# A change to a kernel

A Trainium2 kernel in raw Bass. Each change is traced through the code before it is run; then its result is given, and at the end why.

## The inputs

From the reference program:

~~~python
D_MODEL = 1024
BATCH = 1
SEQ = 256
DEPTH = 2
N_EVEN = (DEPTH + 1) // 2
N_ODD = DEPTH // 2
D_PLE = 256
D_FF = 2816
EPS = 1e-6
N_NORMS = 5
NEG_BIG = -1e30
F_MIN = 1e-6
LB_MAX = 0.999
A_HEADS = 8
A_HEAD_DIM = 64
A_WIDTH = A_HEADS * A_HEAD_DIM
A_CHUNK = 128
B_HEADS = 4
B_KEY_DIM = 128
B_VAL_DIM = 128
B_KW = B_HEADS * B_KEY_DIM
B_VW = B_HEADS * B_VAL_DIM
B_CHUNK = 64
EVEN_IN = 2 * A_WIDTH + 2 * B_KW + 2 * B_VW
EVEN_OUT = A_WIDTH + B_VW
C_HEADS = 8
C_NOPE = 128
C_ROPE = 64
C_V = 128
C_QK = C_NOPE + C_ROPE
Q_LORA = 384
KV_LORA = 256
ODD_IN = Q_LORA + KV_LORA + C_ROPE
ATTN_BLOCK = 128
ROPE_THETA = 10000.0
ATTN_SCALE = C_QK ** -0.5
DEPTH_2 = 1
ATTN_HEADS = 6
ATTN_HEAD_DIM = 64
ATTN_WIDTH = ATTN_HEADS * ATTN_HEAD_DIM
MOBA_BLOCK = 256
MOBA_TOPK = 3
MOBA_QUERY_CHUNK = 64
SSD_HEADS = 6
SSD_HEAD_DIM = 64
SSD_WIDTH = SSD_HEADS * SSD_HEAD_DIM
SSD_GROUPS = 2
SSD_STATE = 128
SSD_CONV = 4
SSD_CHUNK = 128
XBC_WIDTH = SSD_WIDTH + 2 * SSD_GROUPS * SSD_STATE
def setup_inputs(seed=0):
    out = dict(first_inputs(seed))
    for name, value in second_inputs(seed + 1).items():
        if name != "x":
            out[name + "_2"] = value
    return out
def setup_inputs(seed=0):
    import zlib
    import numpy as np
    out = dict(_drawn_inputs(seed))
    spreads = {}
    factors = {'gmlp_v_norm': 8.0,
     'gmlp_b_s': 8.0,
     'hgrn_out_norm': 8.0,
     'mla_q_a_norm': 8.0,
     'mla_kv_a_norm': 8.0,
     'mla_q_norm': 8.0,
     'mla_k_norm': 8.0,
     'conv_b_2': 7.12,
     'd_skip_2': 23.657,
     'ssd_norm_2': 15.111,
     'norm_ffn_2': 2.918,
     'norm_mix_2': 3.086,
     'dt_bias_2': 2.812,
     'a_log_2': 3.428,
     'pool_scale_2': 8.0}
    for name, (base, spread) in spreads.items():
        noise = np.random.default_rng([zlib.crc32(name.encode()), seed]).standard_normal(out[name].shape)
        drawn = base * np.exp(spread * noise) if base else spread * noise
        out[name] = __import__('jax').numpy.asarray(drawn.astype(out[name].dtype))
    for name, factor in factors.items():
        out[name] = (out[name] * factor).astype(out[name].dtype)
    return out
~~~

## The kernel

This version passes the check below. Parts that the changes do not touch are left out, as marked.

~~~python
import math
from contextlib import ExitStack
import concourse.bass as bass
from concourse import mybir
class Steps:
    def __init__(self, sem, names, calls=1):
        self.sem, self.names, self.calls, self.said = sem, names, calls, 0
    def after(self, name, call=0):
        return call * len(self.names) + self.names.index(name) + 1
    def done(self, instruction, name, call=0):
        self.said += 1
        assert self.said == self.after(name, call), (name, self.names[(self.said - 1) % len(self.names)])
        instruction.then_inc(self.sem, 1)
def build_block(nc, io, out):
    f32, f32r, i32 = mybir.dt.float32, mybir.dt.float32r, mybir.dt.int32
    ALU, ACT, AX = mybir.AluOpType, mybir.ActivationFunctionType, mybir.AxisListType
    P = 128
    T, D = io["x"].shape[1:]
    TT = T // P
    KT = D // P
    FF = io["ffn_w_gate"].shape[3]
    HC = 256
    NCH = FF // HC
    EPS = 1e-6
    assert T == 256 and D == 1024 and FF % HC == 0
    SLOT = 2048
    RING = 3
    FFN_SLOTS = 3 * NCH
# ... lines 29 to 31 left out
    for name in PLAN:
        base.append(total)
# ... lines 34 to 37 left out
    for name in PLAN:
        call_base.append([])
        bank_base.append([])
        for c, n in enumerate(FEATURES_OF[name]):
            call_base[-1].append(calls_so_far)
            bank_base[-1].append(banks_so_far)
# ... lines 44 to 48 left out
    with ExitStack() as stack:
        def sb(name, shape, dt=f32):
            return stack.enter_context(nc.sbuf_tensor(name, shape, dt))
        def sem(name):
            return stack.enter_context(nc.semaphore(name))
        SPARE = 10240
        SUM1, SUM2, SUM3, HIGH1, HIGH2, HIGH3 = (1536 + SLOT * i for i in range(6))
        MIX = 1536 + 6 * SLOT
# ... lines 57 to 62 stand in the diff
        x = sb("x_rows", [P, TT, D])
        xn = sb("xn", [P, TT, D])
        hth = sb("hth", [P, KT, T], f32r)
# ... lines 66 to 68 left out
        prod_h = sb("prod_h", [P, 2, T], f32r)
        prod_l = sb("prod_l", [P, 2, T], f32r)
# ... lines 71 to 77 left out
        ones = sb("ones", [P, P])
        mean_sq = sb("mean_sq", [P, TT])
        rstd = sb("rstd", [P, TT])
        minus_half = sb("minus_half", [P, 16])
# ... lines 82 to 90 stand in the diff
        ssd_gain = sb("ssd_gain", [P, 384])
        pool_gain = sb("pool_gain", [P, 256])
        dt_bias = sb("dt_bias", [P, 6])
# ... lines 94 to 102 left out
        arena = sb("arena", [P, 20552])
        ps = stack.enter_context(nc.psum_tensor("ps", [P, 8, 512], f32))
        def bank(b, w=512):
            return ps[:, b, 0:w]
# ... lines 107 to 112 left out
        weights_used = sem("weights_used")
# ... lines 114 to 120 left out
        cols_ready = sem("cols_ready")
# ... lines 122 to 127 left out
        turned = sem("turned")
# ... lines 129 to 134 left out
        prod_ready = sem("prod_ready")
        prod_turned = sem("prod_turned")
        blocks_ready = sem("blocks_ready")
        blocks_out = sem("blocks_out")
        blocks_moved = sem("blocks_moved")
        prod_high = sem("prod_high")
        prod_low = sem("prod_low")
        gain_loaded = sem("gain_loaded")
        stored = sem("stored")
        lb_steps = sem("lb_steps")
        sum_loaded = [sem(f"sum_loaded{j}") for j in range(2)]
        sum_ready, sum_high, sum_low = sem("sum_ready"), sem("sum_high"), sem("sum_low")
# ... lines 147 to 153 stand in the diff
            def __init__(self, s):
                self.sem, self.n = s, 0
            def __call__(self, eng, instruction):
# ... lines 157 to 159 left out
        act_link, dve_link, pool_link = Chain(act_chain), Chain(dve_chain), Chain(pool_chain)
# ... lines 161 to 171 left out
        for s, name in enumerate(PLAN):
# ... lines 173 to 175 left out
                    width[base[s] + j] = 3 * 384
            if name == "hybrid":
                for j in range(2):
# ... lines 179 to 194 stand in the diff
        summed = [base[s] + PLACE["sum", g] for s, name in enumerate(PLAN) if name == "ffn" for g in PAIRS]
        spare = {base[s] + u: u for s in range(1, len(PLAN)) if PLAN[s - 1] == "ple" for u in range(2)}
# ... lines 197 to 202 left out
        def split_high(act, n):
# ... lines 204 to 209 left out
            if n in summed:
                act.wait_ge(last_sum_ready, summed.index(n) + 1)
# ... lines 212 to 217 left out
        def split_low(dve, n):
            if n < 2:
                for j, (ready, done) in enumerate(((first_high, first_low), (high_ready, split_ready))):
                    dve.wait_ge(ready, n + 1)
                    nc.vector.tensor_tensor(first_part(wl, n, j), first_part(raw, n, j), first_part(wh, n, j).bitcast(f32),
                                            ALU.subtract).then_inc(done, 1)
                return
            dve.wait_ge(high_ready, n + 1)
            nc.vector.tensor_tensor(low_of(n)[:, 0:width[n]], raw[:, n % RING, 0:width[n]],
                                    high_of(n)[:, 0:width[n]].bitcast(f32), ALU.subtract)\
              .then_inc(split_ready, 1)
        class Ahead:
            def __init__(self, split):
                self.split, self.n = split, 0
            def through(self, eng, n):
                while self.n <= min(n, total - 1):
                    self.split(eng, self.n)
                    self.n += 1
            def before(self, eng, n):
                self.through(eng, n + RING - 1)
        act_ahead, dve_ahead = Ahead(split_high), Ahead(split_low)
# ... lines 239 to 263 left out
        def project_out(pe, s, c, n, by_halves=True, rest=None, order=(0, 1, 2, 3)):
            for j in range(4):
# ... lines 266 to 270 left out
                for i, (kk, half, tt) in enumerate(pieces):
# ... lines 272 to 276 left out
                    if j == 1 and i == 3 and rest is not None:
                        rest()
                m.then_inc(weights_used, 1)
        def load_square(sp, n, w, order=(0, 1, 2, 3)):
            v = w.rearrange("(k p) n -> p k n", p=P)
            for s, b in enumerate(order):
# ... lines 283 to 289 left out
        def rows_product(pe, n, outs, first_of=None, halfway=None, after_k=None):
            for half in range(2):
                take_slot(pe, n + half)
                for kk in range(4):
                    if first_of is not None and kk % 2 == 0:
# ... lines 295 to 298 left out
                    if after_k is not None:
                        after_k(4 * half + kk)
                if half == 0 and halfway is not None:
                    halfway()
        def columns_product(pe, n, outs, w, first_of=None, halfway=None):
            for half in range(2):
                take_slot(pe, n + half)
                for kk in range(4):
                    if first_of is not None and kk % 2 == 0:
                        turned_by(pe, first_of, 0, 2 * half + kk // 2 + 1)
                    for j, o in enumerate(outs):
                        m = by_columns(o, 4 * half + kk, n + half, kk, w, j * P, half + kk == 0, half + kk == 4)
                m.then_inc(weights_used, 1)
                if half == 0 and halfway is not None:
# ... lines 313 to 325 left out
        def turn_act(act, s, c, n_k, gain=None, banks=(0, 1, 2, 3), dst=None, part=None, order=(0, 1, 2, 3)):
            dst = hth if dst is None else dst
            for i in range(*(part or (0, (n_k + 1) // 2))):
                b = order[i]
                act.wait_ge(turned, bank_base[s][c] + i + 1)
                for k in range(2 * b, min(2 * b + 2, n_k)):
                    o = (k % 2) * T
                    g = 1.0 if gain is None else cols[:, gain + k:gain + k + 1]
                    m = nc.scalar.activation(dst[:, k, :], ps[:, banks[b], o:o + T], ACT.Copy, scale=g)
                m.then_inc(cols_high, 1)
        def turn_dve(dve, s, c, n_k, gain=None, banks=(0, 1, 2, 3), dst=None, dst_h=None, part=None, order=(0, 1, 2, 3)):
            dst = htl if dst is None else dst
            dst_h = hth if dst_h is None else dst_h
            for i in range(*(part or (0, (n_k + 1) // 2))):
                b = order[i]
                dve.wait_ge(cols_high, bank_base[s][c] + i + 1)
                for k in range(2 * b, min(2 * b + 2, n_k)):
                    o = (k % 2) * T
                    g = 1.0 if gain is None else cols[:, gain + k:gain + k + 1]
                    m = nc.vector.scalar_tensor_tensor(out=dst[:, k, :], in0=ps[:, banks[b], o:o + T], scalar=g,
                                                       in1=dst_h[:, k, :].bitcast(f32), op0=ALU.mult, op1=ALU.subtract)
# ... lines 347 to 366 left out
        def tile_dve(dve, s, tt, u, gain):
            for k in range(4 * u, 4 * u + 4):
# ... lines 369 to 372 left out
                m = nc.vector.scalar_tensor_tensor(out=htl[:, k, tt * P:(tt + 1) * P], in0=tile_turned(tt, u, k),
                                                   scalar=cols[:, gain + k:gain + k + 1], in1=hth[:, k, tt * P:(tt + 1) * P].bitcast(f32),
                                                   op0=ALU.mult, op1=ALU.subtract)
# ... lines 376 to 403 left out
        def half_tile_dve(dve, s, tt, u, gain):
# ... lines 405 to 408 left out
            for k in range(4 * u, 4 * u + 4):
                m = nc.vector.scalar_tensor_tensor(out=htl[:, k, tt * P:(tt + 1) * P], in0=ps[:, 2 * tt + u, (k % 4) * P:(k % 4 + 1) * P],
                                                   scalar=cols[:, gain + k:gain + k + 1], in1=hth[:, k, tt * P:(tt + 1) * P].bitcast(f32),
                                                   op0=ALU.mult, op1=ALU.subtract)
            m.then_inc(cols_low, 1)
        def norm_act(act, s, gain, banks=(0, 1, 2, 3)):
# ... lines 415 to 420 left out
            elif PLAN[s] == "hybrid":
# ... lines 422 to 424 left out
            elif gain is not None:
# ... lines 426 to 452 left out
        def norm_dve(dve, s, gain, banks=(0, 1, 2, 3)):
# ... lines 454 to 459 left out
            elif PLAN[s] == "hybrid":
# ... lines 461 to 477 left out
        def rms_row_pe(pe, r, b):
            pe.wait_ge(r_steps, 3 * r + 1)
            for tt in range(TT):
                m = nc.tensor.matmul(ps[:, b, tt * P:(tt + 1) * P], ones[:, :], r_diag[:, tt, :], start=True, stop=True)
# ... lines 482 to 500 left out
        def ffn_load(sp, n, f, w_gate, w_up, w_down):
# ... lines 502 to 507 left out
            def down(slot, k0):
                v = raw_view(slot, 2, D)
                return [(v[:, j:j + 1, :], d[:, k0 + j:k0 + j + 1, :]) for j in range(2)]
            def load_far(sp, q, c):
                if q > 0:
                    sp.wait_ge(sums_used, 3 * q)
                for half, at in ((0, SUM1), (1, SUM3)):
                    v = arena[:, at:at + SLOT].rearrange("p (k n) -> p k n", k=4)
# ... lines 516 to 518 left out
            for i, (kind, c) in enumerate(ORDER):
                j = n + i
                if kind in ("a", "b"):
                    pieces = gate_up(raw_view(j, 4, 2 * HC), "ab".index(kind), c * HC)
                elif kind == "d":
                    pieces = down(j, 2 * c)
                elif kind == "b11":
                    pieces = gate_up(raw_view(j, 4, 2 * HC), 0, c * HC)
                elif kind == "b21":
                    pieces = gate_up(raw_view(j, 4, 2 * HC), 1, c * HC)
                elif kind == "b22":
# ... lines 530 to 534 left out
                elif kind != "sum":
                    if j == 2:
                        sp.wait_ge(raw_loaded[0], 32)
                    load_slot(sp, j, pieces)
                for q, g in enumerate(PAIRS):
# ... lines 540 to 546 stand in the diff
            return (1, 2) if c - 2 in PAIRS else (0, 1)
        def far(c):
            return c - 1 in PAIRS
        def mixed(j):
            return arena[:, MIX + 512 * j:MIX + 512 * (j + 1)].rearrange("p (k t) -> p k t", k=4)
        near_1, far_1 = (xn[:, t, 512:1024] for t in range(2))
        far_0 = arena[:, FAR_ROWS:FAR_ROWS + 2 * HC]
        diag = arena[:, R_DIAG:R_DIAG + TT * P].rearrange("p (t n) -> p t n", t=TT)
        def product_rows(c, tt):
            if far(c):
                return (far_0, far_1)[tt]
            if c in PAIRS:
                return (bank(0), near_1)[tt]
            return bank(gate_banks(c)[tt])
        def row_scale(c, tt):
            return 1.0 if far(c) or (c in PAIRS and tt == 1) else rstd[:, tt:tt + 1]
# ... lines 563 to 569 stand in the diff
            def gate_up(place, k, banks=(0, 1)):
                m = by_rows([bank(b) for b in banks], k, place, k % 4, 2 * HC, k == 0, k == KT - 1)
                if k % 4 == 3:
                    m.then_inc(weights_used, 1)
            def down(c, halfway=None):
                first, last, place = c == 0, c == NCH - 1, n + PLACE["d", c]
                h, l = (last_h, last_l) if last else product_home(c)
                pe.wait_ge(prod_low, f * NCH + TURN.index(c) + 1)
                take_slot(pe, place)
                pieces = [(kk, tt, half) for kk in range(2) for tt in range(TT) for half in range(2)]
                if last:
                    pieces.sort(key=lambda v: (v[1], v[2]) if s == FINAL else v[2])
                for i, (kk, tt, half) in enumerate(pieces):
                    at = kk * D + half * 512
                    m = product(bank(4 + 2 * tt + half), h[:, tt, kk * P:(kk + 1) * P], l[:, tt, kk * P:(kk + 1) * P],
                                wh[:, place % RING, at:at + 512], wl[:, place % RING, at:at + 512],
                                first and kk == 0, last and kk == 1)
                    if last and s == FINAL and i in (3, 5):
                        m.then_inc(final_ready, 1)
                    elif last and i == 3:
                        m.then_inc(half_ready, 1)
                    if halfway is not None and i == 3:
                        halfway()
                m.then_inc(weights_used, 1)
            def turn_product(b=2):
                for tt in range(TT):
                    for kk in range(2):
                        at = tt * HC + kk * P
                        m = nc.tensor.transpose(ps[:, b, at:at + P], prod[:, tt, kk * P:(kk + 1) * P], ident[:, :])
                m.then_inc(prod_turned, 1)
# ... lines 600 to 603 left out
            def first_by_features(pe):
# ... lines 605 to 626 left out
                for b in range(4):
# ... lines 628 to 631 left out
                    elif b in (0, 2) or s == 0:
# ... lines 633 to 639 left out
            def first_by_tiles(pe):
                for tt in range(TT):
# ... lines 642 to 653 left out
                            m.then_inc(weights_used, 1)
                    if tt == 0:
# ... lines 656 to 673 stand in the diff
                    w = slice(kk * 512, (kk + 1) * 512)
                    m = product(bank(b), rows_h(kk), rows_l(kk), w_h[:, w], w_l[:, w], first and kk == 0, last and kk == 3, not first)
# ... lines 676 to 682 left out
            def of_slot(kind, c):
                p = n + PLACE[kind, c]
                take_slot(pe, p)
                return wh[:, p % RING, :], wl[:, p % RING, :]
            def of_sum(high, low):
                return arena_r[:, high:high + SLOT], arena_r[:, low:low + SLOT]
# ... lines 689 to 694 stand in the diff
                pe.wait_ge(prod_ready, f * NCH + TURN.index(c - 1) + 1)
                quarter(0, *near[0], *of_slot("b11", c), True, True).then_inc(weights_used, 1)
# ... lines 697 to 699 left out
                quarter(0, *near[1], *of_slot("b21", c), False, True).then_inc(weights_used, 1)
                pe.wait_ge(sum_low, 3 * q + 3)
# ... lines 702 to 732 stand in the diff
                if s + 1 in ple_of:
# ... lines 734 to 745 stand in the diff
                for tt in tiles or product_tiles(c):
                    if far(c):
                        act.wait_ge(combined, 5 * pair_of(c - 1) + (4, 3)[tt])
                    elif c in PAIRS:
                        act.wait_ge(prod_ready, f * NCH + TURN.index(c))
                        if tt == 1:
                            act.wait_ge(combined, 5 * pair_of(c) + 5)
                    else:
                        act.wait_ge(weights_used, n + PLACE["b", c] + 1)
                    nc.scalar.activation(silu_g[:, tt, :], product_rows(c, tt)[:, 0:HC], ACT.Silu, scale=row_scale(c, tt)).then_inc(silu_ready, 1)
# ... lines 756 to 780 stand in the diff
                act.wait_ge(mix_ready, f + 1)
                nc.scalar.activation(arena_r[:, MIX_HIGH:MIX_HIGH + 4 * 512], arena[:, MIX:MIX + 4 * 512], ACT.Copy)
                v = arena_r[:, MIX_HIGH + 4 * 512:MIX_HIGH + 5 * 512].rearrange("p (k t) -> p k t", k=4)
                nc.scalar.activation(v, rows_turned[:, 4:KT, P:T], ACT.Copy).then_inc(mix_high, 1)
            def sum_high_of(c, j, high, at):
                act.wait_ge(sum_ready, 3 * pair_of(c) + j)
                nc.scalar.activation(arena_r[:, high:high + SLOT], arena[:, at:at + SLOT], ACT.Copy).then_inc(sum_high, 1)
            def evict(c, j):
                if j == 0:
                    act.wait_ge(weights_used, n + PLACE["b11", c] + 1)
# ... lines 791 to 794 left out
            def through(kind, c):
                act_ahead.through(act, n + PLACE[kind, c])
# ... lines 797 to 803 left out
            if s == 0:
                act.wait_ge(cols_turned, 2)
                nc.scalar.activation(cols[:, MIX2:ROWS_A], ps[:, 5, MIX2:ROWS_A], ACT.Copy).then_inc(cols_ready, 1)
                nc.scalar.activation(conv_cols[:, :], ps[:, 5, P:P + ROWS_B], ACT.Copy).then_inc(cols_ready, 1)
# ... lines 808 to 873 stand in the diff
        def ffn_dve(dve, n, s, f):
            def multiply(c):
                for i, tt in enumerate(product_tiles(c)):
                    dve.wait_ge(silu_ready, TT * (f * NCH + TURN.index(c)) + i + 1)
                    m = nc.vector.scalar_tensor_tensor(out=prod[:, tt, :], in0=product_rows(c, tt)[:, HC:2 * HC], scalar=row_scale(c, tt),
                                                       in1=silu_g[:, tt, :], op0=ALU.mult, op1=ALU.mult)
# ... lines 880 to 893 stand in the diff
                                        high[:, :, :].bitcast(f32), ALU.subtract).then_inc(prod_low, 1)
            def pair_of(c):
                return len(PAIRS) * f + PAIRS.index(c)
            def row_diagonals():
                rms(dve, s)
                for tt in range(TT):
                    m = nc.vector.tensor_scalar(diag[:, tt, :], ident[:, :], rstd[:, tt:tt + 1], None, ALU.mult)
                m.then_inc(mix_diag, 1)
            def turned_rows():
                dve_link(dve, nc.vector.tensor_tensor(rows_turned, hth[:, :, :].bitcast(f32), htl[:, :, :].bitcast(f32), ALU.add))
# ... lines 904 to 910 stand in the diff
                dve_link(dve, nc.vector.tensor_tensor(mixed(1), mixed(0), a11, ALU.subtract))
                nc.vector.tensor_tensor(mixed(3), mixed(1), a12, ALU.add).then_inc(mix_ready, 1)
            def mix_low_parts():
                dve.wait_ge(mix_high, f + 1)
                nc.vector.tensor_tensor(arena_r[:, MIX:MIX + 4 * 512], arena[:, MIX:MIX + 4 * 512],
                                        arena_r[:, MIX_HIGH:MIX_HIGH + 4 * 512].bitcast(f32), ALU.subtract)
                at = MIX_HIGH + 4 * 512
                nc.vector.tensor_tensor(arena_r[:, MIX + 4 * 512:MIX + 5 * 512].rearrange("p (k t) -> p k t", k=4), rows_turned[:, 4:KT, P:T],
                                        arena_r[:, at:at + 512].bitcast(f32).rearrange("p (k t) -> p k t", k=4), ALU.subtract).then_inc(mix_low, 1)
            def raw_of(kind, c):
                p = n + PLACE[kind, c]
                dve.wait_ge(raw_loaded[p % RING], 32 * loads_through(p))
                return raw[:, p % RING, :]
            def sum_of(at):
                return arena[:, at:at + SLOT]
            def far_sum(c):
                q = pair_of(c)
                for loaded in sum_loaded:
                    dve.wait_ge(loaded, 32 * (q + 1))
                nc.vector.tensor_tensor(sum_of(SUM3), sum_of(SUM3), sum_of(SUM1), ALU.add).then_inc(sum_ready, 1)
            def near_sums(c):
                q = pair_of(c)
                w = raw_of("b11", c)
                dve.wait_ge(sum_ready, 3 * q + 1)
                dve.wait_ge(mix_low, f + 1)
                nc.vector.tensor_tensor(sum_of(SUM1), sum_of(SUM1), w, ALU.add).then_inc(sum_ready, 1)
                nc.vector.tensor_tensor(sum_of(SUM2), sum_of(SUM3), w, ALU.add).then_inc(sum_ready, 1)
            def last_sum(c):
                p = n + PLACE["sum", c]
                dve.wait_ge(split_ready, p - RING + 1)
                dve.wait_ge(sum_ready, 3 * pair_of(c) + 3)
                nc.vector.tensor_tensor(raw[:, p % RING, :], sum_of(SUM2), raw_of("b21", c), ALU.add).then_inc(last_sum_ready, 1)
            def sum_low_of(c, j, high, at):
                dve.wait_ge(sum_high, 3 * pair_of(c) + j)
                if j == 1:
                    dve.wait_ge(sum_ready, 3 * pair_of(c) + 3)
                if j == 3:
                    dve.wait_ge(last_sum_ready, pair_of(c) + 1)
                nc.vector.tensor_tensor(arena_r[:, at:at + SLOT], arena[:, at:at + SLOT], arena_r[:, high:high + SLOT].bitcast(f32),
                                        ALU.subtract).then_inc(sum_low, 1)
            def combine(c, j):
                q = 5 * pair_of(c)
                if j == 0:
                    dve.wait_ge(evicted, 2 * pair_of(c) + 2)
                    m = nc.vector.tensor_tensor(far_1, far_1, bank(3), ALU.subtract)
                elif j == 1:
                    dve.wait_ge(sums_used, 3 * pair_of(c) + 3)
                    m = nc.vector.tensor_tensor(near_1, near_1, bank(1), ALU.add)
                elif j == 2:
                    dve.wait_ge(combined, q + 2)
                    m = nc.vector.tensor_tensor(far_1, far_1, near_1, ALU.subtract)
                elif j == 3:
                    dve.wait_ge(weights_used, n + PLACE["b22", c] + 1)
                    m = nc.vector.tensor_tensor(far_0, bank(2), near_1, ALU.subtract)
                else:
                    dve.wait_ge(weights_used, n + PLACE["sum", c] + 1)
                    m = nc.vector.tensor_tensor(near_1, near_1, bank(3), ALU.add)
                m.then_inc(combined, 1)
            def through(kind, c):
                dve_ahead.through(dve, n + PLACE[kind, c])
# ... lines 971 to 976 left out
            if s == 0:
                dve.wait_ge(cols_ready, 3)
                nc.vector.tensor_tensor(lb[:, 0, :], cols[:, LB:LB + 4], cols[:, LB:LB + 4], ALU.subtract).then_inc(lb_steps, 1)
            multiply(0)
            row_diagonals()
            if s == 0:
                dve.wait_ge(lb_steps, 2)
                dve_link(dve, nc.vector.reciprocal(lb[:, 2, :], lb[:, 1, :]))
                dve_link(dve, nc.vector.tensor_tensor(lb[:, 2, :], lb[:, 2, :], lb[:, 1, :], ALU.mult))
# ... lines 986 to 1007 stand in the diff
                    combine(c, 2)
                    combine(c, 3)
                    multiply(c + 1)
# ... lines 1011 to 1053 stand in the diff
                turn_dve(dve, s + 1, 0, 2, dst=p_low, dst_h=p_high, banks=(3,))
            if s != FINAL:
                add_result(dve, s, 0.5 if f < 4 else 1.0)
        rows_turned = arena[:, SUM2:SUM2 + KT * T].rearrange("p (k t) -> p k t", k=KT)
# ... lines 1058 to 1060 left out
        last_h, last_l = hth[:, KT - 2:KT, :], htl[:, KT - 2:KT, :]
# ... lines 1062 to 1068 left out
        final_sq = arena[:, 1536:1536 + TT * D].rearrange("p (t n) -> p t n", t=TT)
        last_sq = arena[:, 4096:4097]
# ... lines 1071 to 1077 left out
        p_rows = arena[:, 0:TT * HC].rearrange("p (t n) -> p t n", t=TT)
        ple_sq = arena[:, 1536:1536 + TT * D].rearrange("p (t n) -> p t n", t=TT)
        gained = arena[:, 5120:5120 + TT * D].rearrange("p (t n) -> p t n", t=TT)
        ple_ms = arena[:, 4096:4096 + 2 * TT]
        ple_warm = arena[:, 4104:4105]
        ple_rs = arena[:, 4100:4100 + TT]
        gain_row = arena[:, 512:512 + D]
# ... lines 1085 to 1095 left out
        def ple_pe(pe, s, l):
# ... lines 1097 to 1101 left out
            for tt in range(TT):
                for kk in range(2):
                    for half in range(2):
                        c = kk * D + half * 512
                        m = product(bank(2 * tt + half), p_high[:, kk, tt * P:(tt + 1) * P], p_low[:, kk, tt * P:(tt + 1) * P],
# ... lines 1107 to 1123 left out
            for tt in range(TT):
                for j in (2, 3):
# ... lines 1126 to 1129 left out
                    for i, (kk, half) in enumerate(pieces):
# ... lines 1131 to 1145 left out
        def ple_act(act, s, l):
# ... lines 1147 to 1151 left out
            nc.scalar.activation(ple_warm, ones[:, 0:1], ACT.Sigmoid)
# ... lines 1153 to 1231 left out
        class Arena:
            def __init__(self):
                self.at = 0
            def __call__(self, n, pattern=None, **sizes):
                v = arena[:, self.at:self.at + n]
                self.at += n
                assert self.at <= arena.shape[1], self.at
                return v.rearrange(pattern, **sizes) if pattern else v
        def repeated(v, axis, n):
            v = v.unsqueeze(axis)
            return v.broadcast_to([n if i == axis else d for i, d in enumerate(v.shape)])
# ... lines 1243 to 1292 left out
        def even_load(sp, s):
            n, w = base[s], io["even_w_in"][0]
            for j, c0 in enumerate((1536, 1024, 2048, 512, 0, 2560)):
# ... lines 1296 to 1302 left out
        def even_pe(pe, s):
# ... lines 1304 to 1410 left out
            for j in range(1, 4):
# ... lines 1412 to 1416 left out
                for i, (kk, half, tt) in enumerate(pieces):
# ... lines 1418 to 1478 left out
        def even_pool(pool, s):
# ... lines 1480 to 1493 left out
            for l, w in enumerate(LEVELS):
# ... lines 1495 to 1508 left out
        def even_dve(dve, s):
# ... lines 1510 to 1516 left out
            EV_DVE.done(nc.vector.tensor_tensor(e_f, ps[:, 4:8, 0:T], repeated(r_row[:, :], 1, H), ALU.mult), "f")
# ... lines 1518 to 1529 left out
            mid = repeated(b8[:, :, SB // 2 - 1], 2, SB)
            EV_DVE.done(nc.vector.tensor_tensor(flat(e_mid).rearrange("p (c s) -> p c s", s=SB), b8, mid, ALU.subtract), "diff_mid")
            def halves(l):
                w = LEVELS[l]
                b, z = (flat(v).rearrange("p (c r s) -> p c r s", r=2, s=w // 2) for v in (e_b, e_z[l]))
                return b, z, repeated(b[:, :, 0, w // 2 - 1], 2, w // 2)
            for l in range(len(LEVELS)):
# ... lines 1537 to 1539 left out
                nc.vector.tensor_tensor(z[:, :, 0, :], boundary, b[:, :, 0, :], ALU.subtract)
                EV_DVE.done(nc.vector.tensor_tensor(z[:, :, 1, :], b[:, :, 1, :], boundary, ALU.subtract), f"diff{l}")
            b64 = flat(e_b).rearrange("p (c s) -> p c s", s=BC)
            EV_DVE.done(nc.vector.tensor_tensor(flat(e_last).rearrange("p (c s) -> p c s", s=BC), repeated(lasts, 2, BC), b64,
                                                ALU.subtract), "diff_last")
# ... lines 1545 to 1560 left out
            dve_link(dve, nc.vector.tensor_tensor(e_qn, ps[:, 0:4, 0:T], repeated(r_row[:, :], 1, H), ALU.mult))
# ... lines 1562 to 1565 left out
            def kept(j):
# ... lines 1567 to 1569 left out
                EV_DVE.done(nc.vector.copy_predicated(o, repeated(e_masks[:, level, :].bitcast(i32), 1, 4),
# ... lines 1571 to 2435 left out
        def hybrid_act(act, s):
# ... lines 2437 to 2486 left out
            def row_high(j):
                act.wait_ge(HA_PE.sem, HA_PE.after(f"rows_turned{j}"))
# ... lines 2489 to 2529 left out
        def hybrid_dve(dve, s):
# ... lines 2531 to 2629 left out
            def low(k, n_k, src):
                return nc.vector.tensor_tensor(htl[:, k:k + n_k, :].rearrange("p k t -> p (k t)"), src,
                                               hth[:, k:k + n_k, :].bitcast(f32).rearrange("p k t -> p (k t)"), ALU.subtract)
# ... lines 2633 to 2712 left out
        def load_rows(q, which):
            for dst, at, v in which:
                q.dma_start(dst[at:at + v.shape[0], :], v).then_inc(gains_rows_loaded if v is PARAM_ROWS[0][2] else rows_loaded, 16)
# ... lines 2716 to 2742 left out
        def final_act(act):
            for tt, o, at, name in ((0, slice(0, D), mean_sq[:, 0:1], "0"), (1, slice(0, HD), mean_sq[:, 1:2], "1a"),
                                    (1, slice(HD, D), last_sq, "1b")):
                act.wait_ge(FIN_DVE.sem, FIN_DVE.after("sum" + name))
# ... lines 2747 to 2784 left out
        def _(pool):
# ... lines 2786 to 2792 left out
            nc.gpsimd.memset(ones[:, :], 1.0).then_inc(consts_ready, 1)
# ... lines 2794 to 2807 left out
        def _(act):
            load_rows(act, PARAM_ROWS)
            act.wait_ge(cols_turned, 1)
            nc.scalar.activation(cols[:, 0:MIX2], ps[:, 7, 0:MIX2], ACT.Copy).then_inc(cols_ready, 1)
            act.wait_ge(cols_ready, 1)
# ... lines 2813 to 2829 left out
        def _(dve):
            dve.wait_ge(cols_ready, 1)
# ... lines 2832 to 2883 left out
~~~

## The check

Each version is built for the chip and then run in the instruction-level simulator with its race detector on. The run must end, and the outputs must be finite and agree with the reference within bounds. A version can fail by a data race, a semaphore race, a deadlock, NaN or inf, wrong values, a read of memory that it has not written, or a refusal by the build. The simulator fills memory that was never written with NaN and refuses most reads of bytes that still belong to an earlier tile.

## Change 1, to the kernel above

~~~diff
--- before.py
+++ after.py
@@ -57,6 +57,7 @@
         MIX_HIGH = MIX + 5 * 4 * P
         FAR_ROWS = MIX_HIGH + 5 * 4 * P
         R_DIAG = FAR_ROWS + 2 * HC
+        MOVED = R_DIAG + TT * P
         raw = sb("raw", [P, RING, SLOT])
         wh = sb("wh", [P, RING, SLOT], f32r)
         wl = sb("wl", [P, RING, SLOT], f32r)
@@ -82,9 +83,8 @@
         p_high = sb("p_high", [P, 2, T], f32r)
         p_low = sb("p_low", [P, 2, T], f32r)
         prod_blocks = xn[:, 0, 0:512]
-        bounce = nc.dram_tensor("bounce", [P, 512], f32).ap()
+        bounce = [nc.dram_tensor(f"bounce{j}", [P, 512], f32).ap() for j in range(2)]
         prod_moved = xn[:, 1, 0:512]
-        moved_tiles = prod_moved.rearrange("p (q g t) -> p g q t", q=4, g=4)
         vnorm = sb("vnorm", [P, 512])
         onorm = sb("onorm", [P, 128])
         qk_norm = sb("qk_norm", [P, 2, 64])
@@ -147,7 +147,7 @@
         last_sum_ready = sem("last_sum_ready")
         sums_used = sem("sums_used")
         mix_diag, mix_row, mix_ready = sem("mix_diag"), sem("mix_row"), sem("mix_ready")
-        mix_high, mix_low = sem("mix_high"), sem("mix_low")
+        mix_taken, mix_high, mix_low = sem("mix_taken"), sem("mix_high"), sem("mix_low")
         evicted, combined = sem("evicted"), sem("combined")
         act_chain, dve_chain, pool_chain = sem("act_chain"), sem("dve_chain"), sem("pool_chain")
         class Chain:
@@ -179,16 +179,18 @@
                     width[base[s] + 2 + j] = 4 * 384
                     width[base[s] + 4 + j] = 4 * 262
         PAIRS = (5,)
-        ORDER = [("a", 0), ("b", 0), ("a", 1), ("b", 1), ("d", 0)]
-        waiting, c = [1], 2
-        while c < NCH - 1:
+        ORDER, waiting, c = [], [], 0
+        while c < NCH:
             if c in PAIRS:
                 ORDER += [("b11", c), ("b21", c), ("b22", c), ("d", waiting.pop(0)), ("sum", c)]
-                waiting, c = [c + 1, c], c + 2
+                waiting, c = waiting + [c + 1, c], c + 2
             else:
-                ORDER += [("a", c), ("b", c)] + [("d", w) for w in waiting]
-                waiting, c = [c], c + 1
-        ORDER += [("a", c), ("b", c)] + [("d", w) for w in waiting] + [("d", c)]
+                ORDER += [("a", c), ("b", c)]
+                if len(waiting) > 1:
+                    ORDER.append(("d", waiting.pop(0)))
+                waiting, c = waiting + [c], c + 1
+        LAST_DOWN = [ORDER[-1][1]] + waiting
+        ORDER += [("d", w) for w in waiting]
         assert len(ORDER) == FFN_SLOTS
         PLACE = {what: i for i, what in enumerate(ORDER)}
         TURN = [c for kind, c in ORDER if kind == "d"]
@@ -540,7 +542,7 @@
                     if i == PAIR_LOADS[g]:
                         sp.wait_ge(weights_used, n + 2)
                         load_far(sp, len(PAIRS) * f + q, g)
-        PAIR_LOADS = {g: (7 if q == 0 else PLACE["d", PAIRS[0]]) for q, g in enumerate(PAIRS)}
+        PAIR_LOADS = {g: max(6, PLACE["a", g - 1]) for g in PAIRS}
         def gate_banks(c):
             if c == 1:
                 return (2, 3)
@@ -563,7 +565,11 @@
         def product_tiles(c):
             return (1, 0) if far(c) else (0, 1)
         def product_home(c):
-            return (p_high, p_low) if far(c) else (prod_h, prod_l)
+            return (p_high, p_low) if TURN.index(c) % 2 else (prod_h, prod_l)
+        def moved_home(c):
+            return arena[:, MOVED:MOVED + 512] if TURN.index(c) % 2 else prod_moved
+        def moved_tiles(c):
+            return moved_home(c).rearrange("p (q g t) -> p g q t", q=4, g=4)
         def prod_tiles(v):
             return v[:, :, :].rearrange("p t (k q m) -> p (t k) q m", k=2, q=4)
         def ffn_pe(pe, n, s, f):
@@ -656,18 +662,20 @@
                         turn_tile(pe, s, 1, 0)
                         turn_tile(pe, s, 1, 1)
             def plain(c, between=None):
+                if c - 2 in PAIRS:
+                    pe.wait_ge(combined, 5 * (len(PAIRS) * f + PAIRS.index(c - 2)) + 4)
+                elif c > 1:
+                    pe.wait_ge(prod_ready, f * NCH + TURN.index(0 if c == 2 else c - 1) + 1)
                 for half, kind in enumerate("ab"):
                     take_slot(pe, n + PLACE[kind, c])
                     for kk in range(4):
                         gate_up(n + PLACE[kind, c], 4 * half + kk, gate_banks(c))
                     if half == 0 and between is not None:
                         between()
-            def turn_first():
-                pe.wait_ge(prod_ready, f * NCH + 1)
-                turn_product(0)
+            def spread_rstd():
                 pe.wait_ge(mix_diag, f + 1)
                 for tt in range(TT):
-                    m = nc.tensor.matmul(ps[:, 1, tt * P:(tt + 1) * P], ones[:, :], diag[:, tt, :], start=True, stop=True)
+                    m = nc.tensor.matmul(ps[:, 7, tt * P:(tt + 1) * P], ones[:, :], diag[:, tt, :], start=True, stop=True)
                 m.then_inc(mix_row, 1)
             def quarter(b, rows_h, rows_l, w_h, w_l, first, last):
                 for kk in range(4):
@@ -689,6 +697,7 @@
             def pair(c):
                 q = len(PAIRS) * f + PAIRS.index(c)
                 near = [of_tile(v, 0, 0) for v in (hth, htl)], [of_tile(v, 0, 1) for v in (hth, htl)]
+                pe.wait_ge(prod_ready, f * NCH + TURN.index(c - 1))
                 pe.wait_ge(mix_low, f + 1)
                 pe.wait_ge(sum_low, 3 * q + 1)
                 quarter(3, *of_mix(2), *of_sum(HIGH3, SUM3), True, True).then_inc(sums_used, 1)
@@ -702,31 +711,27 @@
                 quarter(1, *of_mix(1), *of_sum(HIGH2, SUM2), True, True).then_inc(sums_used, 1)
                 pe.wait_ge(evicted, 2 * q + 2)
                 quarter(2, *of_mix(3), *of_slot("b22", c), False, True).then_inc(weights_used, 1)
-                down(c - 1)
+                down(ORDER[PLACE["b22", c] + 1][1])
                 pe.wait_ge(combined, 5 * q + 1)
                 quarter(3, *of_mix(4), *of_slot("sum", c), False, True).then_inc(weights_used, 1)
-                pe.wait_ge(combined, 5 * q + 4)
             if after_ple(s):
                 first_by_tiles(pe)
             else:
                 first_by_features(pe)
-            plain(1, turn_first)
-            if s == 0:
-                pe.wait_ge(cols_ready, 3)
-            down(0)
-            pe.wait_ge(prod_ready, f * NCH + 2)
-            pe.wait_ge(mix_ready, f + 1)
-            waiting, c = [1], 2
+            plain(1, spread_rstd)
+            c = 2
             while c < NCH - 1:
                 if c in PAIRS:
                     pair(c)
-                    waiting, c = [c + 1, c], c + 2
+                    c += 2
                 else:
                     plain(c)
-                    for w in waiting:
-                        down(w)
-                    pe.wait_ge(prod_ready, f * NCH + TURN.index(c) + 1)
-                    waiting, c = [c], c + 1
+                    if c == 2:
+                        pe.wait_ge(mix_taken, f + 1)
+                        if s == 0:
+                            pe.wait_ge(cols_ready, 3)
+                    down(ORDER[PLACE["b", c] + 1][1])
+                    c += 1
             def turn_last():
                 pe.wait_ge(prod_ready, (f + 1) * NCH)
                 turn_product()
@@ -734,12 +739,10 @@
                     pe.wait_ge(p_loaded, 16 * (ple_of[s + 1] + 1))
                     turn_bank(0, 2, p_rows, 3)
             plain(NCH - 1)
-            if len(waiting) == 1:
-                down(waiting[0], turn_last)
-            else:
-                down(waiting[0])
-                turn_last()
-                down(waiting[1])
+            for w in LAST_DOWN[:-2]:
+                down(w)
+            turn_last()
+            down(LAST_DOWN[-2])
             down(NCH - 1)
         def ffn_act(act, n, s, f):
             def silu(c, tiles=None):
@@ -756,25 +759,25 @@
             def pair_of(c):
                 return len(PAIRS) * f + PAIRS.index(c)
             def moves(c):
-                return f * (NCH - 2) + TURN.index(c)
+                return f * (NCH - 1) + TURN.index(c) + 1
             def move_out(c):
                 act.wait_ge(blocks_ready, moves(c))
-                act.dma_start(bounce, prod_blocks).then_inc(blocks_out, 16)
+                act.dma_start(bounce[TURN.index(c) % 2], prod_blocks).then_inc(blocks_out, 16)
             def move_in(c):
                 act.wait_ge(blocks_out, 16 * moves(c))
                 if TURN.index(c) > 1:
-                    act.wait_ge(prod_low, f * NCH + TURN.index(c))
-                act.dma_start(prod_moved.rearrange("p (q c) -> p q c", q=4),
-                              bounce.rearrange("(q n) (r c) -> (n r) q c", q=4, r=4)).then_inc(blocks_moved, 16)
+                    act.wait_ge(prod_low, f * NCH + TURN.index(c) - 1)
+                act.dma_start(moved_home(c).rearrange("p (q c) -> p q c", q=4),
+                              bounce[TURN.index(c) % 2].rearrange("(q n) (r c) -> (n r) q c", q=4, r=4)).then_inc(blocks_moved, 16)
             def moved(c):
                 act.wait_ge(blocks_moved, 16 * moves(c))
             def high(c):
                 moved(c)
-                if not far(c) and PLACE["d", c] > 4:
-                    act.wait_ge(weights_used, n + max(PLACE["d", w] for w in TURN[:TURN.index(c)] if not far(w)) + 1)
-                nc.scalar.activation(prod_tiles(product_home(c)[0]), moved_tiles, ACT.Copy).then_inc(prod_high, 1)
+                if TURN.index(c) > 1:
+                    act.wait_ge(weights_used, n + PLACE["d", TURN[TURN.index(c) - 2]] + 1)
+                nc.scalar.activation(prod_tiles(product_home(c)[0]), moved_tiles(c), ACT.Copy).then_inc(prod_high, 1)
             def high_turned(i, b, to):
-                act.wait_ge(prod_turned, 2 * f + i)
+                act.wait_ge(prod_turned, f + i)
                 nc.scalar.activation(to[:, :, :], bank(b).rearrange("p (t k) -> p t k", t=TT), ACT.Copy)\
                   .then_inc(prod_high, 1)
             def mix_high_parts():
@@ -808,66 +811,62 @@
                 act.wait_ge(lb_steps, 1)
                 nc.scalar.activation(lb[:, 1, :], lb[:, 0, :], ACT.Exp).then_inc(lb_steps, 1)
             rms(act, s)
+            def next_of(c):
+                return TURN[TURN.index(c) + 1]
             silu(0)
-            through("d", 0)
-            high_turned(1, 0, prod_h)
+            act_ahead.through(act, n + 4)
+            move_out(0)
             act_ahead.through(act, n + 5)
+            move_in(0)
             silu(1)
             act_ahead.through(act, n + 6)
             move_out(1)
-            mix_high_parts()
+            if PAIRS:
+                mix_high_parts()
+            high(0)
             move_in(1)
-            act_ahead.through(act, n + 7)
-            high(1)
-            late, c = None, 2
+            c = 2
             while c < NCH - 1:
                 if c in PAIRS:
+                    k = ORDER[PLACE["b22", c] + 1][1]
                     evict(c, 0)
-                    high(c - 1)
-                    through("d", c - 1)
+                    high(next_of(k))
+                    through("d", k)
                     evict(c, 1)
                     through("sum", c)
                     silu(c + 1)
                     act_ahead.through(act, n + PLACE["sum", c] + 1)
                     move_out(c + 1)
-                    silu(c, (0,))
+                    silu(c)
                     move_in(c + 1)
                     act_ahead.through(act, n + PLACE["sum", c] + 2)
-                    silu(c, (1,))
+                    move_out(c)
                     act_ahead.through(act, n + PLACE["sum", c] + 3)
-                    high(c + 1)
-                    move_out(c)
-                    act_ahead.through(act, n + PLACE["sum", c] + 4)
                     move_in(c)
-                    late, c = c, c + 2
+                    c += 2
                     continue
-                pair_next = c + 1 in PAIRS
-                if pair_next:
+                k = ORDER[PLACE["b", c] + 1][1]
+                if c + 1 in PAIRS:
                     sum_high_of(c + 1, 1, HIGH3, SUM3)
-                    through("b11", c + 1)
+                act_ahead.through(act, n + PLACE["a", c] + 3)
+                if c + 1 in PAIRS:
                     sum_high_of(c + 1, 2, HIGH1, SUM1)
                     sum_high_of(c + 1, 3, HIGH2, SUM2)
-                elif late is None:
-                    through("a", c + 1)
+                high(next_of(k))
                 silu(c)
-                if late is not None:
-                    high(late)
-                    through("a", c + 1)
-                    late = None
-                through(*(("b21", c + 1) if pair_next else ("b", c + 1)))
+                act_ahead.through(act, n + PLACE["b", c] + 3)
                 move_out(c)
-                if pair_next:
-                    through("b22", c + 1)
+                act_ahead.through(act, n + PLACE["d", k] + 3)
                 move_in(c)
-                if not pair_next:
-                    through("d", c)
-                    high(c)
                 c += 1
+            act_ahead.through(act, n + PLACE["a", c] + 3)
+            high(LAST_DOWN[1])
             silu(c)
-            if late is not None:
-                high(late)
+            for k, after in zip(LAST_DOWN, LAST_DOWN[2:-1]):
+                act_ahead.through(act, n + PLACE["d", k] + 2)
+                high(after)
             act_ahead.through(act, n + FFN_SLOTS)
-            high_turned(2, 2, last_h)
+            high_turned(1, 2, last_h)
             if s + 1 in ple_of:
                 turn_act(act, s + 1, 0, 2, dst=p_high, banks=(3,))
             act_ahead.before(act, n + FFN_SLOTS - 1)
@@ -880,14 +879,14 @@
                 m.then_inc(prod_ready, 1)
             def turn_blocks(c):
                 dve.wait_ge(prod_ready, f * NCH + TURN.index(c) + 1)
-                if TURN.index(c) > 1:
-                    dve.wait_ge(blocks_out, 16 * (f * (NCH - 2) + TURN.index(c) - 1))
+                if TURN.index(c) > 0:
+                    dve.wait_ge(blocks_out, 16 * (f * (NCH - 1) + TURN.index(c)))
                 nc.vector.transpose(prod_blocks.rearrange("p (r g t) -> p g r t", r=4, g=4),
                                     prod[:, :, :].rearrange("p t (k n r) -> p (t k) r n", k=2, r=4)).then_inc(blocks_ready, 1)
             def low(c):
                 h, l = product_home(c)
                 dve.wait_ge(prod_high, f * NCH + TURN.index(c) + 1)
-                nc.vector.tensor_tensor(prod_tiles(l), moved_tiles, prod_tiles(h).bitcast(f32), ALU.subtract).then_inc(prod_low, 1)
+                nc.vector.tensor_tensor(prod_tiles(l), moved_tiles(c), prod_tiles(h).bitcast(f32), ALU.subtract).then_inc(prod_low, 1)
             def low_turned(c, b, to, high):
                 dve.wait_ge(prod_high, c + (f * NCH + 1))
                 nc.vector.tensor_tensor(to[:, :, :], bank(b).rearrange("p (t k) -> p t k", t=TT),
@@ -904,7 +903,10 @@
             def mix_rows():
                 v = rows_turned
                 dve.wait_ge(mix_row, f + 1)
-                dve_link(dve, nc.vector.tensor_tensor(v, v, repeated(bank(1, T), 1, KT), ALU.mult))
+                nc.vector.tensor_tensor(v, v, repeated(bank(7, T), 1, KT), ALU.mult).then_inc(mix_taken, 1)
+            def mix():
+                v = rows_turned
+                dve.wait_ge(mix_taken, f + 1)
                 a11, a12, a21, a22 = (v[:, 4 * half:4 * half + 4, tt * P:(tt + 1) * P] for tt in range(TT) for half in range(2))
                 nc.vector.tensor_tensor(mixed(2), a11, a21, ALU.subtract)
                 dve_link(dve, nc.vector.tensor_tensor(mixed(0), a21, a22, ALU.subtract))
@@ -986,22 +988,25 @@
                 dve_link(dve, nc.vector.tensor_tensor(lb[:, 0, :], lb[:, 2, :], lb[:, 2, :], ALU.subtract))
                 dve_link(dve, nc.vector.tensor_scalar(lb[:, 0, :], lb[:, 0, :], 0.0, 0.999, ALU.max, ALU.min))
                 dve_link(dve, nc.vector.tensor_scalar(lb[:, 1, :], lb[:, 0, :], -1.0, 1.0, ALU.mult, ALU.add))
+            def next_of(c):
+                return TURN[TURN.index(c) + 1]
+            turn_blocks(0)
             dve_ahead.through(dve, n + 4)
             turned_rows()
-            low_turned(0, 0, prod_l, prod_h)
+            mix_rows()
             dve_ahead.through(dve, n + 5)
-            mix_rows()
+            mix()
             multiply(1)
             turn_blocks(1)
-            far_sum(PAIRS[0])
             dve_ahead.through(dve, n + 6)
             mix_low_parts()
-            dve_ahead.through(dve, n + 7)
-            low(1)
-            late, c = None, 2
+            low(0)
+            c = 2
             while c < NCH - 1:
                 if c in PAIRS:
-                    through("d", c - 1)
+                    k = ORDER[PLACE["b22", c] + 1][1]
+                    low(next_of(k))
+                    through("d", k)
                     combine(c, 0)
                     through("sum", c)
                     combine(c, 1)
@@ -1011,43 +1016,34 @@
                     turn_blocks(c + 1)
                     dve_ahead.through(dve, n + PLACE["sum", c] + 1)
                     combine(c, 4)
-                    dve_ahead.through(dve, n + PLACE["sum", c] + 2)
                     multiply(c)
                     turn_blocks(c)
-                    low(c + 1)
-                    dve_ahead.through(dve, n + PLACE["sum", c] + 4)
-                    late, c = c, c + 2
+                    dve_ahead.through(dve, n + PLACE["sum", c] + 3)
+                    c += 2
                     continue
-                pair_next = c + 1 in PAIRS
-                if pair_next:
-                    if c + 1 != PAIRS[0]:
-                        far_sum(c + 1)
+                k = ORDER[PLACE["b", c] + 1][1]
+                if c + 1 in PAIRS:
+                    far_sum(c + 1)
                     near_sums(c + 1)
                     sum_low_of(c + 1, 1, HIGH3, SUM3)
-                    through("b11", c + 1)
-                elif late is None:
-                    through("a", c + 1)
+                dve_ahead.through(dve, n + PLACE["a", c] + 3)
+                low(next_of(k))
                 multiply(c)
                 turn_blocks(c)
-                if late is not None:
-                    low(late)
-                    through("a", c + 1)
-                    late = None
-                if pair_next:
+                if c + 1 in PAIRS:
                     sum_low_of(c + 1, 2, HIGH1, SUM1)
-                    through("b21", c + 1)
+                dve_ahead.through(dve, n + PLACE["b", c] + 3)
+                if c + 1 in PAIRS:
                     last_sum(c + 1)
                     sum_low_of(c + 1, 3, HIGH2, SUM2)
-                    through("b22", c + 1)
-                    low(c)
-                else:
-                    through("b", c + 1)
-                    through("d", c)
-                    low(c)
+                dve_ahead.through(dve, n + PLACE["d", k] + 3)
                 c += 1
+            dve_ahead.through(dve, n + PLACE["a", c] + 3)
+            low(LAST_DOWN[1])
             multiply(NCH - 1)
-            if late is not None:
-                low(late)
+            for k, after in zip(LAST_DOWN, LAST_DOWN[2:-1]):
+                dve_ahead.through(dve, n + PLACE["d", k] + 2)
+                low(after)
             dve_ahead.through(dve, n + FFN_SLOTS)
             low_turned(NCH - 1, 2, last_l, last_h)
             if s + 1 in ple_of:
~~~

### Trace

1. The hunks in order.
 - `MOVED = R_DIAG + TT * P` is a new arena offset.
 - `bounce` becomes two DRAM tensors, and `moved_tiles` becomes a function.
 - `mix_taken` is a new semaphore.
 - ORDER is rebuilt with downs lagging two chunks, and `LAST_DOWN` is new.
 - `PAIR_LOADS` moves the far load.
 - `product_home` and `moved_home` alternate by TURN parity.
 - `plain` gains waits, `turn_first` becomes `spread_rstd` on bank 7, and `pair` gains a wait.
 - The PE loop and tail are rewritten.
 - On ACT, `moves`, `move_out`, `move_in`, `high`, `high_turned` and the loop change.
 - On DVE, `turn_blocks`, `low`, `mix_rows`/`mix` and the loop change.

2. Space. MIX = 1536 + 12288 = 13824, MIX_HIGH = 16384, FAR_ROWS = 18944, R_DIAG = 19456 and MOVED = 19712. The end is 20224, below the arena's 20552. Whether another stage prefetches into that range is in left-out lines.

3. ORDER by hand, NCH = 2816/256 = 11: a0 0, b0 1, a1 2, b1 3, a2 4, b2 5, d0 6, a3 7, b3 8, d1 9, a4 10, b4 11, d2 12, b11 13, b21 14, b22 15, d3 16, sum 17, a7 18, b7 19, d4 20, a8 21, b8 22, d6 23, a9 24, b9 25, d5 26, a10 27, b10 28, d7 29, d8 30, d9 31, d10 32. That is 33, so the assert holds. TURN = [0,1,2,3,4,6,5,7,8,9,10] and LAST_DOWN = [7,8,9,10]. The multiplies run in the same order as TURN.

4. Gate banks. Chunk 2 writes banks 0 and 1 after `prod_ready` 1, so multiply(0) has read them. Chunk 3 waits for 3 and chunk 4 for 4. Pair 5 waits for 4 before bank 3, then for 5 before bank 0. Chunk 7 uses banks 1 and 2 after `combined` 5q+4, which covers combines 1 and 3. Chunk 8 waits for 8, which includes multiply(5) and multiply(7). All are ordered.

5. Bank 7. `spread_rstd` writes it after `mix_diag`; DVE reads it in `mix_rows` and raises `mix_taken`. PE waits `mix_taken` f+1 before down(0), the first write to banks 4 to 7. In between, plain(2) touches banks 0 and 1 only. The operand is PSUM plus SBUF on VectorE, which is legal.

6. Counts. `prod_turned` rises once per ffn, matching `f + i` with i = 1. `prod_high` rises ten times from `high` and once from `high_turned`, so `low_turned` waiting for 10 + 11f + 1 agrees. `blocks_ready` rises ten times, matching `f * (NCH - 1)`.

7. Is there a cycle at the tail? PE runs plain(10), down(7), down(8), turn_last, down(9), down(10). ACT and DVE split through slot 30, which needs slot 27 used; then high(8) and low(8), silu and multiply(10). Slot 31 needs 28 used; high(9) waits for d7, whose low(7) came at c = 9. Slot 33 needs d8. Each supplier precedes, so no deadlock shows here. The middle trip c = 3 (k = 1, high(2) after d0) is served too.

8. The bounce path: is `blocks_out` unambiguous? turn_blocks(c) waits for all previous outs of the ffn, so only one out is in flight. That holds for 6 then 5 as well: turn_blocks(5) waits 16 * 6 = 96.

9. Is `blocks_moved` unambiguous? In the first trips ACT does high(0), then move_in(1); high(1), then move_in(2). Each `high` waits for the earlier load before the next is issued. The pair trip c = 5 differs. With k = 3, high(4) comes first (80). Then come silu(6), move_out(6), silu(5), `move_in(c + 1)` for 6, `move_out(c)` and `move_in(c)` for 5. No `moved(6)` stands between the two loads; the old `high(c + 1)` there was removed.

10. What might order load 5 behind load 6? move_in(5) waits `blocks_out` 112 and `prod_low` 6 - 1 = 5, which is low(4). turn_blocks(5) waits for out 6 only. Nothing waits for in 6. So both loads add 16 to `blocks_moved` from 80 while in flight. The next wait is high(6), in trip c = 7, for 96. Completion of load 5 alone, or a mixture of engines' increments, can meet it. The Trainium skill on DMA says that completion is not FIFO per issuing engine, and that two in-flight DMAs sharing a semaphore can satisfy the first one's wait early. `high(6)` then reads arena MOVED, possibly before load 6 lands. This is a wait that different increments can meet, in every ffn.

11. Remaining: p_high at the tail. `product_home` gives index 9, chunk 9, to p_high and p_low. PE does turn_last, whose `turn_bank(0, 2, p_rows, 3)` precedes down(9). ACT then runs `turn_act(act, s + 1, 0, 2, dst=p_high, banks=(3,))`, waiting only for `turned`. Is down(9) covered otherwise? `act_ahead.through(act, n + FFN_SLOTS)` reaches slot 33, reusing slot 30's ring place, which is d8. Slot 34, which would need d9, comes only with `act_ahead.before` afterwards. So ACT writes p_high while PE may be reading it. The old code gave p_high only to far chunk 6, whose down was long finished. This is a second fault, a data race, in ffns followed by a ple stage. DVE's write of p_low has the same gap.

12. prod_moved and MOVED reuse: move_in(idx) waits low(idx - 2), for example `prod_low` 2 before index 3's load, where low(1) has finished. This matches the two homes.

13. Far load at i = 10: SUM1 and SUM3 are filled later than before, and far_sum(5) runs in trip 4 after slots through 9 are split, so slot 10's load is free to issue. No cycle.

14. Weighing. Two faults stand: the `blocks_moved` wait, in the first ffn's pair trip, and the p_high overwrite, met only at the end of an ffn before a ple stage. The first is met earlier and rests wholly on printed lines. The forecast is a semaphore race, with the data race as the alternative if the detector treats one queue's DMAs as ordered.

Verdict before the run: it fails with a semaphore race (chance of passing: 4 in 100).

### Result

The version failed with a data race.

~~~text
RaceCondition: Single-core race (core 0)
WRITE(p_high) without proper synchronization with prior op READ(p_high) which is DVE instruction #319, but this WRITE is only synchronized with DVE instructions through #317.
Prior Instruction I-3531 : DVE TensorTensor wait:S[prod_high]>=21 out=[dt.float32r@p_low_set:[[512, 128], [1, 512]]] in=[dt.float32@arena_set+19712:[[20552, 128], [32, 4], [128, 4], [1, 32]], dt.float32@p_high_set:[[512, 128], [1, 512]]] op=AluOpType.subtract  update:S[prod_low]++1
Current Instruction I-1695 : ACT Activation wait:S[turned]>=17 out=[dt.float32r@p_high_set:[[512, 128], [1, 256]]] in=[dt.float32@ps_set+1536:[[4096, 128], [1, 256]], 0, 1, 0] func=ActivationFunctionType.Copy 
~~~

## Trying a fix

Step 11 found it: in I-3531, `prod_high` 21 is 11 + 9 + 1, so DVE's `low(9)` reads `p_high`; I-1695 is ACT's `turn_act`. ACT must wait for `down(9)`, itself behind `low(9)`. Step 10's overlapping loads also get a wait.

~~~diff
--- before.py
+++ after.py
@@ -843,4 +843,5 @@
                     move_out(c)
                     act_ahead.through(act, n + PLACE["sum", c] + 3)
+                    moved(c + 1)
                     move_in(c)
                     c += 2
@@ -869,4 +870,5 @@
             high_turned(1, 2, last_h)
             if s + 1 in ple_of:
+                act.wait_ge(weights_used, n + PLACE["d", LAST_DOWN[-2]] + 1)
                 turn_act(act, s + 1, 0, 2, dst=p_high, banks=(3,))
             act_ahead.before(act, n + FFN_SLOTS - 1)
~~~

The `weights_used` wait covers PE's reads in `down(9)` and, through `prod_low`, DVE's read. `turn_dve` follows ACT's `cols_high`, so `p_low` is covered too. PE can finish `down(9)` without the guarded writes, and load 6 is issued before its new wait, so neither wait closes a cycle. No count changes. The remaining risk is a hidden fault in a later stage, such as a left-out use of the arena from 19712 on. Chance of passing: 82 in 100.

The patched version passed the check.

The run confirms that both waits together pass the simulator's check; the patched version was not run on a chip. The `weights_used` wait cures the reported fault and gives up any overlap of `turn_act` into `p_high` with `down(9)`. The wait `moved(c + 1)` is likely more order than needed: no run reported `blocks_moved` or tested that hunk alone. It holds load 5 back until load 6 has landed.

## Why change 1 failed

The rule is in the Trainium skill's overview: engines run in parallel, and unsynchronised access to the same memory is a hazard. Before the change, `product_home` gave `p_high` only to far chunk 6, whose low and down were finished long before `turn_act`. On a chip, `low(9)` could subtract overwritten values and `down(9)` could multiply by them, so the results on a chip could be wrong too (not run).

The trace in hindsight. Step 14 went wrong. It ranked step 10's `blocks_moved` wait first, but the run reported the `p_high` race in the ffn with f = 1, and nothing for the pair trip with f = 0. Step 10 also passes over what its own wait for `blocks_out` 112 brings. That count needs out 5, which ACT issued on its queue after load 6. The DMA page of the Trainium skill lets a completion increment land only after every earlier write from that engine. If both transfers spread over the same engines, load 6 has landed before load 5 is issued, and the two loads are never in flight together, against step 10's "Nothing waits for in 6".

Step 11 had the right write, `turn_act` into `p_high`, and the right missing wait. It named PE's `down(9)` as the reader and for DVE only the `p_low` write, missing that `low(9)` itself reads `p_high`. The tail order shows it: DVE runs `multiply(NCH - 1)` before `low(after)`, while `turn_last` waits for the multiply and not for that low.

Step 13 understates the splits. Trip 3 ends with `PLACE["d", k] + 3` = 12, so slots through 12, not 9, are split before `far_sum(5)`; its conclusion is unchanged.

The PE pair of step 11 is likely real in the failing version.

To carry over. When a change rotates temporaries between two homes, find which home the last items get and check that the next stage's first write to it is ordered after every reader, directly or through other waits, the low-part subtraction as well as the matmul.
